# Raw-semaphore interleave of two fp32 tensors: ordering of the last trip, which weaves into a retired input buffer, and the semaphore tail

A Trainium2 kernel in Tile, reviewed for correctness before it was run.

## The reference

~~~python
import numpy as np
def setup_inputs():
    batch, seq, dim = 32, 256, 1024
    return {
        "x": np.random.randn(batch, seq, dim).astype(np.float32),
        "y": np.random.randn(batch, seq, dim).astype(np.float32),
    }
def reference(x: np.ndarray, y: np.ndarray) -> np.ndarray:
    batch, seq, dim = x.shape
    result = np.zeros((batch, seq, dim * 2), dtype=np.float32)
    result[..., 0::2] = x
    result[..., 1::2] = y
    return result.astype(np.float32)
import numpy as _np_drawn
_drawn = setup_inputs
def setup_inputs():
    _np_drawn.random.seed(255864058)
    return _drawn()
~~~

## The kernel before

This version failed with a data race:

~~~text
RaceCondition: Single-core race (core 0)
WRITE(pair0) without proper synchronization with prior op READ(pair0) which is DVE instruction #25, but this WRITE is only synchronized with DVE instructions through #24.
Prior Instruction I-160 : DVE TensorCopy wait:S[osem]>=96 out=[dt.float32@ot_set:[[16384, 128], [2, 4096]]] in=[dt.float32@pair0_set:[[16384, 128], [1, 4096]]]  update:S[woven]++1
Current Instruction I-166 : DVE TensorCopy wait:S[xsem1]>=64 out=[dt.float32@pair0_set:[[16384, 128], [2, 4096]]] in=[dt.float32@pair1_set:[[16384, 128], [1, 4096]]]  update:S[woven]++1
~~~

~~~python
import concourse.bass as bass
import concourse.tile as tile
from concourse import mybir
def _interleave(nc, x, y, out):
    P = 128
    W = 8192
    H = W // 2
    total = 1
    for s in x.shape:
        total *= s
    n = total // (P * W)
    assert n * P * W == total
    def rows(ap, names, k):
        flat = ap.rearrange("b s d -> (b s d)")
        return flat[k * names : (k + 1) * names].rearrange("(p w) -> p w", p=P)
    fp32 = mybir.dt.float32
    pair = [nc.alloc_sbuf_tensor(f"pair{b}", [P, 2 * W], fp32).ap() for b in (0, 1)]
    xt = [p[:, :W] for p in pair]
    yt = [p[:, W:] for p in pair]
    ot = nc.alloc_sbuf_tensor("ot", [P, 2 * W], fp32).ap()
    xsem = [nc.alloc_semaphore(f"xsem{b}") for b in (0, 1)]
    hsem = nc.alloc_semaphore("hsem")
    ysem = [nc.alloc_semaphore(f"ysem{b}") for b in (0, 1)]
    woven = nc.alloc_semaphore("woven")
    osem = nc.alloc_semaphore("osem")
    last = nc.alloc_semaphore("last")
    xs = [rows(x, P * W, k) for k in range(n)]
    ys = [rows(y, P * W, k) for k in range(n)]
    os_ = [rows(out, 2 * P * W, k) for k in range(n)]
    nc.sync.dma_start(out=xt[0][:, :H], in_=xs[0][:, :H]).then_inc(xsem[0], 16)
    nc.scalar.dma_start(out=xt[0][:, H:], in_=xs[0][:, H:]).then_inc(hsem, 16)
    def load(k):
        b = k % 2
        if k:
            nc.sync.dma_start(out=xt[b], in_=xs[k]).then_inc(xsem[b], 16)
        nc.sync.dma_start(out=yt[b], in_=ys[k]).then_inc(ysem[b], 16)
    load(0)
    load(1)
    for k in range(n):
        nc.sync.wait_ge(woven, 4 * k + 4)
        src = ot if k < n - 1 else pair[n % 2]
        nc.sync.dma_start(out=os_[k], in_=src).then_inc(
            osem if k < n - 1 else last, 16
        )
        if k + 2 < n:
            load(k + 2)
    for k in range(n):
        b = k % 2
        dst = ot if k < n - 1 else pair[n % 2]
        nc.vector.wait_ge(xsem[b], 16 * (k // 2 + 1))
        if k == 0:
            nc.vector.wait_ge(hsem, 16)
        elif k < n - 1:
            nc.vector.wait_ge(osem, 16 * k)
        for first, half in ((0, xt[b]), (1, yt[b])):
            if first:
                nc.vector.wait_ge(ysem[b], 16 * (k // 2 + 1))
            for h in (0, 1):
                nc.vector.tensor_copy(
                    out=dst[:, 2 * h * H + first : 2 * (h + 1) * H : 2],
                    in_=half[:, h * H : (h + 1) * H],
                ).then_inc(woven, 1)
    nc.scalar.wait_ge(osem, 16 * (n - 1))
    nc.scalar.wait_ge(woven, 4 * n)
    used = sorted(s.num for s in [*xsem, hsem, *ysem, osem, woven])
    assert used == list(range(used[0], used[-1] + 1)), used
    nc.scalar.sem_clear(range(used[0], used[-1] + 1))
    nc.sync.nop(nofuse=True).wait_op(last, 16, "sem-ge").then_inc(last, -16)
def kernel_body(tc, x, y, out):
    nc = tc.nc
    tc.close()
    tc.compile()
    _interleave(nc, x, y, out)
    blocks = nc.main_func.blocks
    for engine in (mybir.EngineType.SP, mybir.EngineType.Activation):
        opening = blocks[0].instructions
        at, moved = next(
            (b, i)
            for b in blocks[1:]
            for i in b.instructions
            if i.engine == engine and i.opcode == "DMACopy"
        )
        assert not (moved.sync_info and moved.sync_info.on_wait)
        body = at.instructions
        body.remove(moved)
        gate = next(
            n
            for n, i in enumerate(opening)
            if i.engine == engine and i.opcode == "Drain"
        )
        opening.insert(gate, moved)
        at.instructions = body
        blocks[0].instructions = opening
_INS = ['x', 'y']
_OUTS = [((32, 256, 2048), 'float32')]
def kernel(**inputs):
    import numpy as _np
    import concourse.bacc as _bacc
    import concourse.tile as _tile
    from concourse import mybir as _mybir
    from concourse.bass_utils import run_bass_kernel_spmd as _run
    nc = _bacc.Bacc("TRN2", target_bir_lowering=False, num_devices=1)
    arrays, args = {}, []
    for name in _INS:
        a = _np.ascontiguousarray(inputs[name])
        if a.dtype.kind in "iu":
            a = a.astype(_np.int64)
        arrays[f"in_{name}_dram"] = a
        args.append(nc.dram_tensor(f"in_{name}_dram", a.shape, _mybir.dt.from_np(a.dtype), kind="ExternalInput").ap())
    for i, (shape, dtype) in enumerate(_OUTS):
        dt = _mybir.dt.from_np(_np.dtype(dtype))
        args.append(nc.dram_tensor(f"out_{i}_dram", shape, dt, kind="ExternalOutput").ap())
    with _tile.TileContext(nc) as tc:
        kernel_body(tc, *args)
    r = _run(nc, [arrays], core_ids=[0])
    got = tuple(r.results[0][f"out_{i}_dram"] for i in range(len(_OUTS)))
    return got[0]
~~~

## The change

The kernel interleaves x and y element by element in eight trips. Two input buffer pairs are loaded by DMA, VectorE weaves each pair into `ot` with stride-2 copies, and SP stores the result. The last trip weaves into `pair[n % 2]`, whose inputs are already consumed, so it need not wait for the previous store to leave `ot`. The change makes VectorE wait on its own `woven` count before that trip, so the reads of that pair by the previous trip are finished before it is overwritten.

~~~diff
--- before.py
+++ after.py
@@ -51,8 +51,10 @@
         if k == 0:
             nc.vector.wait_ge(hsem, 16)
         elif k < n - 1:
             nc.vector.wait_ge(osem, 16 * k)
+        else:
+            nc.vector.wait_ge(woven, 4 * k)
         for first, half in ((0, xt[b]), (1, yt[b])):
             if first:
                 nc.vector.wait_ge(ysem[b], 16 * (k // 2 + 1))
             for h in (0, 1):
~~~

## The check

The check is the build for the chip, then a run in the instruction-level simulator with its race detector on. The run must end, and the outputs must be finite and agree with the reference within bounds. The ways it can end:

A. it passes
B. a data race: two accesses to the same memory (SBUF, PSUM or DRAM) that nothing orders, a PSUM bank conflict among them
C. a semaphore race: a wait that different increments can meet, or an increment or clear that is not ordered with a wait and can change what the wait sees
D. deadlock or hang: instructions wait on each other for ever, whether the build finds the cycle, the simulator stops, or the run times out
E. NaN or inf turns up in an output or on the way
F. wrong values: finite, but they differ from the reference by more than the check allows
G. a read of memory that was never written or still holds another tile's data, or an access out of bounds
H. the build refuses the kernel: no space, an operand or instruction that the hardware rules do not allow, or a check of the builder such as low-precision accumulation
I. the chip stops the program with an error

## The review, before the run

Sizes: 32·256·1024 / (128·8192) gives n = 8. SBUF per partition is two pairs of 64 KiB plus `ot` at 64 KiB, 192 KiB in all. The SBUF page of the Trainium skill gives about 208 KiB usable, and the previous version already built with these buffers.

**The changed place.** Trip k = 7 has b = 1, reads `pair[1]` and writes `pair[0]`.
- The earlier readers of `pair[0]` are the four copies of k = 6, which raise `woven` from 24 to 28.
- The reported race was a write synchronized only through DVE #24 against the read in #25.
- `nc.vector.wait_ge(woven, 4 * k)` waits for 28, so #25 to #28 are all complete. Only DVE increments `woven`, in order, so no other increment can meet the wait.
- All 28 increments come from earlier VectorE instructions that do not depend on this wait, so it cannot deadlock.

**Other users of `pair[0]` at k = 7.** The last load into it is load(6). VectorE waited for it with `xsem[0]` >= 64 and `ysem[0]` >= 64 at k = 6. No load(8) is issued, because of `if k + 2 < n`. Stores 0 to 6 read only `ot`. The final store reads `pair[0]` after `woven` >= 32.

**`ot`.** Trip k in 1..6 waits `osem` >= 16k, so store k-1 is done before the overwrite. Each store waits `woven` >= 4k+4. Trip 7 does not touch `ot`.

**Load semaphores.** `xsem[b]` and `ysem[b]` each receive four increments of 16, and the waits are 16, 32, 48, 64. Load k+2 is issued only after `woven` >= 4k+4, which implies load k has landed, so no two DMAs in flight share a semaphore. For k = 0, the first half of x uses `xsem[0]` and the second uses `hsem`, and both are awaited. `osem` likewise has one store in flight at a time. Its total is 112, which the tail awaits.

**Refilling the pairs.** load(k+2) overwrites pair b only after all four copies of trip k are counted.

**Tail, the place that deserves the least trust.** Scalar waits `osem` >= 112 and `woven` >= 32, then clears a range that includes `woven`.
- SP also waits `woven` >= 32 before the last store. Nothing orders that SP wait before the ACT clear.
- `osem` >= 112 proves only that SP issued store 6, which precedes this wait in SP's program. The same 32nd increment releases both engines.
- On a chip, a clear that ran first would strand SP. In simulation SP is normally already parked and should wake on the increment, so a hang is unlikely.
- A detector that compares clears with earlier waits would report it. The earlier failure came before the clear ran, so it does not settle the question.
- The other cleared semaphores are safe. VectorE's waits on them, and its new wait for 28, precede its last increments. SP's waits through 28 precede the completion of store 6.
- `last` is outside the cleared range and is decremented on the SP instruction that waits for it.

**Layout and numerics.** Slices `2*h*H + first : 2*(h+1)*H : 2` put x on even and y on odd columns, 4096 elements per copy on both sides. Partition p of x holds 8192 consecutive elements, and the matching output row holds 16384, so flattened order agrees. Plain fp32 copies are exact. Every element of `ot` or `pair[0]` is written before its store.

**Build.** The block surgery moves only the first SP and ACT DMAs. The new VectorE wait does not affect it, and the previous version got through it.

The data race is closed. The unordered `woven` clear is a real weakness that no line closes. The forecast rests on the simulator accepting a clear whose competing wait has already been released.

Chances: A 0.53, B 0.04, C 0.33, D 0.05, E 0.005, F 0.015, G 0.01, H 0.015, I 0.005.

Forecast: A

## The result

The version failed with a semaphore race.

~~~text
SemaphoreRace: Activation (I-174) clears semaphore 105:woven from 32 to 0 and is not ordered after SP (I-115)'s wait for it >= 32, which this update can make false again: on hardware the wait may pass before that, after it, or never.
~~~

## The repair

A later version passed the same check. Against the failing version:

~~~diff
--- before.py
+++ after.py
@@ -62,11 +62,10 @@
                     out=dst[:, 2 * h * H + first : 2 * (h + 1) * H : 2],
                     in_=half[:, h * H : (h + 1) * H],
                 ).then_inc(woven, 1)
-    nc.scalar.wait_ge(osem, 16 * (n - 1))
-    nc.scalar.wait_ge(woven, 4 * n)
+    nc.sync.wait_ge(osem, 16 * (n - 1))
     used = sorted(s.num for s in [*xsem, hsem, *ysem, osem, woven])
     assert used == list(range(used[0], used[-1] + 1)), used
-    nc.scalar.sem_clear(range(used[0], used[-1] + 1))
+    nc.sync.sem_clear(range(used[0], used[-1] + 1))
     nc.sync.nop(nofuse=True).wait_op(last, 16, "sem-ge").then_inc(last, -16)
 def kernel_body(tc, x, y, out):
     nc = tc.nc
~~~

## Why

**The fault.** Two engines wait for the same last increment, and one of them then clears the semaphore without knowing whether the other has seen it. With n = 8, the store loop's `nc.sync.wait_ge(woven, 4 * k + 4)` asks for 32 only at k = 7. That is the SP wait for `woven` >= 32 in the message.

The tail on the Activation queue is `nc.scalar.wait_ge(osem, 16 * (n - 1))`, then `nc.scalar.wait_ge(woven, 4 * n)`, then `nc.scalar.sem_clear(...)`. The assertion on `used` makes the cleared numbers contiguous, and `woven` is among them.

**What orders what.** The Activation wait for `woven` >= 32 orders the clear after all 32 VectorE copies. It does not show that SP has passed its wait for 32.

The wait for `osem` >= 112 proves that store 6 completed. SP therefore issued that store, after passing its wait for 28. At k = 6 the test `if k + 2 < n` is false, so SP's next step is the wait for 32, and nothing tells Activation that SP has passed it.

**How the message comes about.** The 32nd copy raises `woven` to 32 and both waits become true. Two orders are then open. If SP sees 32 first, the last store is issued and the clear is harmless. If the clear takes effect first, `woven` is 0 and no increment remains to bring it back to 32. The message says this: the clear "is not ordered after" SP's wait, which may pass "before that, after it, or never".

**The new line is not the cause.** `nc.vector.wait_ge(woven, 4 * k)` waits for 28 before the last trip. That wait precedes VectorE's last four increments, so any clear after `woven` >= 32 is ordered behind it. The line answers the earlier data race, and it stays in the version that passed. The tail is identical in the version before. That run reported the data race and said nothing about the tail.

**The repair.** `nc.sync.sem_clear(...)` is the line that removes the fault. The clear now sits on SP behind SP's own wait for 32 in the store loop, so program order puts it after that wait. This cures the fault rather than hiding it, because SP alone now clears `woven` and no wait for 32 remains on another engine.

`nc.sync.wait_ge(osem, 16 * (n - 1))` moves with the clear. It keeps the clear of `osem` behind store 6's completion, which SP's wait on `woven` alone would not guarantee. The deleted `nc.scalar.wait_ge(woven, 4 * n)` needs no replacement, since the loop already makes SP wait for 32.

The other cleared semaphores were safe and stay so. VectorE's waits on `xsem`, `hsem`, `ysem` and `osem` all come before its 32nd increment. `last` lies outside the cleared range, and the unchanged closing `nop` on SP both waits for it and lowers it.

**Not settled.** Whether the deleted wait on Activation could have stayed there harmlessly is not run. If it stayed, the clear on SP would in turn be unordered with that wait, so deleting it appears to be part of the cure. How often the bad order would occur is not shown.

## On a chip

Yes, in principle: if the clear on Activation takes effect before SP has read 32, SP waits for ever, the last store is never issued and the run hangs. This rests on the code, on the tool's words "or never", and on the Trainium skill's "Trainium Architecture — The Big Picture", which says that the engines run their own instruction streams and synchronize only through semaphores. No chip run is shown, so the likelihood is unknown.

## The review in hindsight

The review found the cause and chose another letter. It wrote "Nothing orders that SP wait before the ACT clear" and "The same 32nd increment releases both engines", which is the message in substance, and gave C 0.33.

The step that went wrong is "The forecast rests on the simulator accepting a clear whose competing wait has already been released." The line "In simulation SP is normally already parked and should wake on the increment" argues from likely timing and bears on a hang, which was not reported; it does not bear on a detector that asks for order. The review named such a detector itself, "A detector that compares clears with earlier waits would report it", and gave it the smaller chance.

The failure of the earlier version already spoke against this. That message said the write was "only synchronized with DVE instructions through #24", although both accesses sat in the same VectorE stream. It judged by proven order, not by which access came first.

The review was right that the earlier failure "does not settle the question" of the tail, but a race detector that asks for proof was the more probable reading. Its account of the new wait, the data buffers and the load semaphores stands.

## What to carry to other kernels

When a kernel clears semaphores at its end, list every wait on each cleared semaphore and show that each one has passed before the clear. Waiting for the same count on the clearing engine orders the clear after the increments, not after another engine's wait. Putting the clear on the engine that holds the last such wait lets program order cover that engine's own waits; a wait on any other engine must still be shown to have passed earlier, and the waits for other completions that raise a cleared semaphore belong in front of the clear. After curing one race, read the unchanged tail again, because the earlier report may have named only the first fault reached.
